# A change to a kernel

A Trainium2 kernel in Tile for eight cores. Each change is traced through the code before it is run; then its result is given, and at the end why.

## The inputs

From the reference program:

~~~python
D_MODEL = 1024
BATCH = 1
SEQ = 1024
DEPTH = 1
HEAD_DIM = 64
NSA_HEADS = 8
NSA_KV_GROUPS = 2
NSA_HPG = NSA_HEADS // NSA_KV_GROUPS
NSA_WIDTH = NSA_HEADS * HEAD_DIM
CMP_BLOCK = 32
CMP_STRIDE = 16
SLC_BLOCK = 64
SLC_TOPK = 16
WIN = 512
FORCE_SCORE = 1.0e4
DIL_HEADS = 8
DIL_WIDTH = DIL_HEADS * HEAD_DIM
DIL_PATTERNS = ((128, 1), (512, 4), (2048, 16))
Q_BLOCK = 128
RMS_EPS = 1e-6
N_ALIBI_HEADS = NSA_HEADS + DIL_HEADS
C_NSA_Q = NSA_WIDTH
C_NSA_KV = 6 * NSA_KV_GROUPS * HEAD_DIM
C_NSA_GATE = 3 * NSA_HEADS
C_NSA_Z = NSA_WIDTH
C_DIL_QKV = 3 * DIL_WIDTH
C_DIL_Z = DIL_WIDTH
C_MERGE = 2 * D_MODEL
C_IN = C_NSA_Q + C_NSA_KV + C_NSA_GATE + C_NSA_Z + C_DIL_QKV + C_DIL_Z + C_MERGE
kernel_name = 'nsa_dilated_hybrid_block'
_drawn_inputs = setup_float32
def setup_float32(seed: int = 0) -> dict:
    key = jax.random.key(0)
    ks = jax.random.split(key, 13)
    hd = HEAD_DIM
    def nrm(k, shape, scale):
        return jax.random.normal(k, shape, jnp.float32) * scale
    return {
        'x': nrm(ks[0], (BATCH, SEQ, D_MODEL), 1.0),
        'norm_g': 1.0 + nrm(ks[1], (DEPTH, D_MODEL), 0.05),
        'w_in': nrm(ks[2], (DEPTH, D_MODEL, C_IN), D_MODEL ** -0.5),
        'cmp_pos_k': nrm(ks[3], (DEPTH, CMP_BLOCK, hd), 0.1),
        'cmp_w1_k': nrm(ks[4], (DEPTH, CMP_BLOCK, hd, hd), (CMP_BLOCK * hd) ** -0.5),
        'cmp_w2_k': nrm(ks[5], (DEPTH, hd, hd), hd ** -0.5),
        'cmp_pos_v': nrm(ks[6], (DEPTH, CMP_BLOCK, hd), 0.1),
        'cmp_w1_v': nrm(ks[7], (DEPTH, CMP_BLOCK, hd, hd), (CMP_BLOCK * hd) ** -0.5),
        'cmp_w2_v': nrm(ks[8], (DEPTH, hd, hd), hd ** -0.5),
        'w_br_nsa': nrm(ks[9], (DEPTH, NSA_WIDTH, D_MODEL), NSA_WIDTH ** -0.5),
        'w_br_dil': nrm(ks[10], (DEPTH, DIL_WIDTH, D_MODEL), DIL_WIDTH ** -0.5),
        'w_out': nrm(ks[11], (DEPTH, D_MODEL, D_MODEL), D_MODEL ** -0.5),
        'final_g': 1.0 + nrm(ks[12], (D_MODEL,), 0.05),
    }
def setup_float32(seed=0):
    import zlib
    import numpy as np
    out = dict(_drawn_inputs(seed))
    spreads = {}
    factors = {'norm_g': 3.587, 'cmp_pos_k': 8.0, 'cmp_w1_k': 3.6, 'cmp_w2_k': 3.553, 'cmp_pos_v': 5.347}
    for name, (base, spread) in spreads.items():
        noise = np.random.default_rng([zlib.crc32(name.encode()), seed]).standard_normal(out[name].shape)
        drawn = base * np.exp(spread * noise) if base else spread * noise
        out[name] = __import__('jax').numpy.asarray(drawn.astype(out[name].dtype))
    for name, factor in factors.items():
        out[name] = (out[name] * factor).astype(out[name].dtype)
    return out
def setup_inputs():
    return {k: jnp.asarray(v).astype(jnp.bfloat16) for k, v in setup_float32(0).items()}
~~~

## The kernel

This version passes the check below.

~~~python
import ml_dtypes
import numpy as np
import concourse.bass as bass
import concourse.tile as tile
from concourse import mybir
BF = mybir.dt.bfloat16
H16 = mybir.dt.float16
F32 = mybir.dt.float32
ACT = mybir.ActivationFunctionType
ALU = mybir.AluOpType
AX = mybir.AxisListType
NEG = -1.0e30
GROUPS = [list(range(8))]
C_KV = 512
C_G = 1280
C_ZN = 1304
C_QD = 1816
C_KD = 2328
C_VD = 2840
C_ZD = 3352
C_MG = 3864
def input_shard_spec():
    return {"x": (None, ("core_a", "core_b", "hbm"), None)}
def _bf(a):
    return np.ascontiguousarray(np.asarray(a, np.float32).astype(ml_dtypes.bfloat16))
def _split3(v):
    v = np.asarray(v, np.float64)
    hi = v.astype(np.float16).astype(np.float64)
    mid = (v - hi).astype(np.float16).astype(np.float64)
    lo = (v - hi - mid).astype(np.float16).astype(np.float64)
    return hi, mid, lo
def _tables():
    s = 2.0 ** (-8.0 * np.arange(1, 17) / 16)
    s = s.astype(np.float32).astype(np.float64)
    pos = np.arange(1024)
    qtab = np.zeros((8, 2, 32, 1024))
    for c in range(8):
        for b in range(2):
            sl = s[2 * c + b]
            parts = _split3(sl)
            vp = _split3(-sl * pos)
            for i in range(3):
                qtab[c, b, i] = parts[i]
                qtab[c, b, 3 + i] = parts[i]
                qtab[c, b, 6 + i] = vp[i]
    def krows(kpos, sel):
        t = np.zeros((35, len(kpos)))
        t[0:3] = (kpos // 128) * 128
        t[3:6] = kpos % 128
        t[6:9] = 1.0
        t[32 + sel] = -64.0
        return t
    ktab = np.stack([krows(pos, 0), krows(pos, 1)])
    ctab = krows(np.arange(64) * 16 + 31, 2)
    q = np.arange(128)[:, None]
    u = np.arange(1024)[None, :]
    def mult(d):
        return (
            ((d >= 0) & (d <= 128)).astype(float)
            + ((d >= 0) & (d <= 512) & (d % 4 == 0))
            + ((d >= 0) & (d % 16 == 0))
        )
    a_dil = np.where(mult(q - (u - 896)) > 0, 0.0, NEG)
    m_dil = mult(u - q)
    masks = np.concatenate([a_dil, m_dil], axis=1)
    h = np.float16
    pair = (np.arange(128)[:, None] % 64 == np.arange(128)[None, :] % 64).astype(np.float32)
    return qtab.astype(h), ktab.astype(h), ctab.astype(h), _bf(masks), np.eye(128).astype(h), pair
DENSE = [[0], [1], [7, 2], [3, 6], [5, 4]]
WINDOW = [[1, 6], [7, 0], [3], [5, 4], [2]]
PE = mybir.EngineType.PE
SP = mybir.EngineType.SP
DVE = mybir.EngineType.DVE
ACTE = mybir.EngineType.Activation
def _layout(b):
    at, banks = {}, []
    for bi, kbs in enumerate(WINDOW if b == 1 else DENSE):
        off = 0
        for kb in kbs:
            r0 = kb - kb % 2
            r1 = min(8, kb + 5) if b == 1 else 8
            r1 += r1 % 2
            at[kb] = (bi, off, r0, r1)
            off += 64 * (r1 - r0)
        lo = 64 if kbs[0] % 2 else 0
        hi = off - (64 if b == 1 and kbs[-1] % 2 == 0 and kbs[-1] + 4 < 8 else 0)
        banks.append((kbs, lo, hi, off))
    return at, banks
def kernel(tc: tile.TileContext, ins: dict, outs: list) -> None:
    nc = tc.nc
    tabs = _tables()
    names = ("qtab_c", "ktab_c", "ctab_c", "masks_c", "eye_c", "pair_c")
    drams = [nc.inline_tensor(t, name=n) for t, n in zip(tabs, names)]
    with (
        tc.sbuf_pool(name="sb", bufs=1) as sb,
        tc.sbuf_pool(name="wk", bufs=2) as wk,
        tc.psum_pool(name="pb", bufs=2) as pb,
        tc.psum_pool(name="pp", bufs=2) as pp,
        tc.psum_pool(name="ps", bufs=2) as ps,
    ):
        _body(tc, nc, ins, outs, drams, sb, wk, pb, pp, ps)
def _body(tc, nc, ins, outs, drams, sb, wk, pb, pp, ps):
    region = tc.manual_schedule(engines={SP, PE})
    region.__enter__()
    x, w_in, out = ins["x"], ins["w_in"], outs[0]
    qtab, ktab, ctab, masks, eye, pair = drams
    wv = w_in[0].rearrange("(kt p) c -> p kt c", p=128)
    xo = sb.tile([128, 1024], BF, name="xo")
    nc.sync.dma_start(out=xo[:], in_=x[0])
    g8 = sb.tile([8, 128], BF, name="g8")
    nc.scalar.dma_start(out=g8[:], in_=ins["norm_g"][0].rearrange("(a b) -> a b", a=8))
    wkv = sb.tile([128, 8, 768], BF, name="wkv", tag="wkv")
    wh = sb.tile([128, 8, 192], BF, name="wh")
    nc.sync.dma_start(out=wkv[:, 0:4, :], in_=wv[:, 0:4, C_KV : C_KV + 768])
    pid = nc.sync.partition_id()
    def hcol(base):
        return bass.ds(base + pid * 64, 64)
    for i, base in enumerate([0, C_QD, C_KD]):
        nc.sync.dma_start(out=wh[:, :, i * 64 : (i + 1) * 64], in_=wv[:, :, hcol(base)])
    nc.sync.dma_start(out=wkv[:, 4:8, :], in_=wv[:, 4:8, C_KV : C_KV + 768])
    mhalf = sb.tile([128, 1], F32, name="mhalf")
    nc.vector.memset(mhalf[:], -0.5)
    ident_t = sb.tile([128, 128], H16, name="ident")
    ident = ident_t[:]
    nc.gpsimd.memset(ident, 1.0)
    nc.gpsimd.affine_select(
        ident, ident, pattern=[[-1, 128]], compare_op=ALU.is_equal, fill=0.0, base=0, channel_multiplier=1
    )
    zb = sb.tile([128, 1024], BF, name="zb")
    nc.vector.memset(zb[:], 0.0)
    junk = sb.tile([128, 1024], BF, name="junk")
    ssq = sb.tile([128, 2], F32, name="ssq")
    nc.scalar.activation(junk[:, 0:512], xo[:, 0:512], ACT.Square, scale=1.0 / 32, accum_out=ssq[:, 0:1])
    nc.vector.tensor_tensor_reduce(
        junk[:, 512:1024], xo[:, 512:1024], xo[:, 512:1024], 1.0 / 1024, 0.0, ALU.mult, ALU.add, ssq[:, 1:2]
    )
    ms = sb.tile([128, 1], F32, name="ms")
    nc.vector.tensor_scalar(ms[:], ssq[:, 0:1], ssq[:, 1:2], 1e-6, ALU.add, ALU.add)
    rstd = sb.tile([128, 1], F32, name="rstd")
    rstd_i = nc.gpsimd.tensor_tensor(rstd[:], ms[:], mhalf[:], ALU.pow)
    diag = sb.tile([128, 128], H16, name="diag")
    nc.vector.tensor_scalar(diag[:], ident, rstd[:], None, ALU.mult)
    gp = ps.tile([128, 512], F32, name="gp", tag="s")
    nc.tensor.matmul(gp[:, 0:8], lhsT=g8[:], rhs=ident[0:8, 0:8], start=True, stop=True)
    gT = sb.tile([128, 8], F32, name="gT")
    nc.vector.tensor_copy(gT[:], gp[:, 0:8])
    xT = sb.tile([128, 8, 128], H16, name="xT")
    for h in range(2):
        tp = pp.tile([128, 4, 128], F32, name="tp", tag="p")
        for i in range(4):
            kt = 4 * h + i
            nc.tensor.matmul(
                tp[:, i, :], lhsT=xo[:, kt * 128 : (kt + 1) * 128], rhs=diag[:], start=True, stop=True
            )
        nc.vector.tensor_tensor(
            xT[:, 4 * h : 4 * h + 2, :],
            tp[:, 0:2, :],
            gT[:, 4 * h : 4 * h + 2].unsqueeze(2).to_broadcast([128, 2, 128]),
            ALU.mult,
        )
        for i in (2, 3):
            nc.scalar.mul(xT[:, 4 * h + i, :], tp[:, i, :], gT[:, 4 * h + i : 4 * h + i + 1])
    wr = sb.tile([128, 8, 67], BF, name="wr")
    wz = sb.tile([128, 8, 128], BF, name="wz")
    qn = sb.tile([128, 1024], H16, name="qn")
    qd = sb.tile([128, 1024], H16, name="qd")
    kd = sb.tile([128, 1024], H16, name="kd")
    kc = sb.tile([128, 64], H16, name="kc")
    ks = sb.tile([128, 1024], H16, name="ks")
    kw = sb.tile([128, 1024], H16, name="kw")
    nc.vector.tensor_copy(qd[64:65, 0:1], xT[64:65, 5, 0:1])
    nc.sync.dma_start(out=qd[64:96, :], in_=qtab[bass.ds(pid, 1), 1].rearrange("a r c -> (a r) c"))
    nc.sync.dma_start(out=kd[64:99, :], in_=ktab[0])
    mk = sb.tile([128, 2048], BF, name="mk")
    nc.sync.dma_start(out=mk[:], in_=masks[:, :])
    a_dil = mk[:, 0:1024]
    m_dil = mk[:, 1024:2048]
    nc.sync.dma_start(out=wr[:, :, 0:64], in_=wv[:, :, hcol(C_VD)])
    for i, col in enumerate([hcol(C_ZN), hcol(C_ZD)]):
        nc.sync.dma_start(out=wz[:, :, i * 64 : (i + 1) * 64], in_=wv[:, :, col])
    wg = wv[:, :, C_G : C_G + 24].rearrange("p kt (b h) -> p kt b h", b=3)
    for b in range(3):
        nc.sync.dma_start(out=wr[:, :, 64 + b : 65 + b], in_=wg[:, :, b, bass.ds(pid, 1)])
    w1 = sb.tile([128, 32, 64], BF, name="w1")
    w2 = sb.tile([128, 64], BF, name="w2")
    pos = sb.tile([32, 128], BF, name="pos")
    nc.sync.dma_start(out=kc[64:99, :], in_=ctab[:, :])
    for i, n in enumerate(("k", "v")):
        p = slice(i * 64, (i + 1) * 64)
        nc.sync.dma_start(out=w1[p, :, :], in_=ins["cmp_w1_" + n][0].rearrange("l d e -> d l e"))
        nc.sync.dma_start(out=w2[p, :], in_=ins["cmp_w2_" + n][0])
        nc.sync.dma_start(out=pos[:, p], in_=ins["cmp_pos_" + n][0])
    nc.sync.dma_start(out=qn[64:96, :], in_=qtab[bass.ds(pid, 1), 0].rearrange("a r c -> (a r) c"))
    nc.sync.dma_start(out=ks[64:99, :], in_=ktab[0])
    nc.sync.dma_start(out=kw[64:99, :], in_=ktab[1])
    wmg = sb.tile([128, 8, 2048], BF, name="wmg")
    for n in (2, 3, 0, 1):
        nc.sync.dma_start(
            out=wmg[:, :, n * 512 : (n + 1) * 512], in_=wv[:, :, C_MG + n * 512 : C_MG + (n + 1) * 512]
        )
    wo = sb.tile([128, 8, 1024], BF, name="wo")
    nc.sync.dma_start(out=wo[:], in_=ins["w_out"][0].rearrange("(kt p) c -> p kt c", p=128))
    xr = sb.tile([128, 2, 512], BF, name="xr")
    fg = sb.tile([128, 512], BF, name="fg")
    for j in range(2):
        p = slice(64 * j, 64 * j + 64)
        c = slice(512 * j, 512 * j + 512)
        nc.sync.dma_start(out=xr[p], in_=x[0, :, c].rearrange("(h i) f -> i h f", h=2))
        nc.sync.dma_start(out=fg[p, :], in_=ins["final_g"][c].partition_broadcast(64))
    pairm = sb.tile([128, 128], F32, name="pairm")
    nc.sync.dma_start(out=pairm[:], in_=pair[:, :])
    a_slc_t = sb.tile([128, 1024], BF, name="a_slc")
    a_win_t = sb.tile([128, 640], BF, name="a_win")
    a_cmp_t = sb.tile([128, 512], BF, name="a_cmp")
    t_diag_t = sb.tile([128, 128], BF, name="t_diag")
    t_far_t = sb.tile([128, 128], BF, name="t_far")
    t_cmp_t = sb.tile([128, 1024], BF, name="t_cmp")
    t_dil_t = sb.tile([128, 1024], BF, name="t_dil")
    a_slc, a_win, a_cmp = a_slc_t[:], a_win_t[:], a_cmp_t[:]
    t_diag, t_far, t_cmp, t_dil = t_diag_t[:], t_far_t[:], t_cmp_t[:], t_dil_t[:]
    def tri(o, i, pattern, op, base, cm):
        nc.gpsimd.affine_select(o, i, pattern=pattern, compare_op=op, fill=NEG, base=base, channel_multiplier=cm)
    def build_masks():
        nc.gpsimd.memset(a_slc[:, 0:896], 0.0)
        nc.gpsimd.memset(a_win[:, 128:512], 0.0)
        tri(a_slc[:, 896:1024], zb[:, 0:128], [[-1, 128]], ALU.is_ge, 0, 1)
        tri(a_win[:, 512:640], zb[:, 0:128], [[-1, 128]], ALU.is_ge, 0, 1)
        tri(a_win[:, 0:128], zb[:, 0:128], [[1, 128]], ALU.is_gt, 0, -1)
        tri(t_diag, zb[:, 0:128], [[1, 128]], ALU.is_ge, 0, -1)
        tri(t_far, zb[:, 0:128], [[-1, 128]], ALU.is_gt, 0, 1)
        for i in range(8):
            tri(a_cmp[:, i * 64 : (i + 1) * 64], zb[:, 0:64], [[-16, 64]], ALU.is_ge, 128 * i - 31, 1)
        tri(t_cmp, zb[:], [[1, 1024]], ALU.is_ge, -31, -16)
        nc.gpsimd.tensor_scalar(t_dil, m_dil, 0.0, NEG, ALU.is_equal, ALU.mult)
    xa = [sb.tile([128, 8, 512], H16, name="xa%d" % i, tag="xa%d" % i) for i in range(2)]
    cT = sb.tile([128, 1056], H16, name="cT")
    vkv = sb.tile([128, 8, 128], H16, name="vkv")
    snd = sb.tile([128, 4, 8, 128], H16, name="snd", tag="snd")
    dump = ps.tile([128, 512], F32, name="dump", tag="s")
    def warm(n):
        for _ in range(n):
            nc.tensor.matmul(dump[:], lhsT=ident, rhs=xo[:, 0:512], start=True, stop=True)
    landed = [xa[0][:], xa[1][:], ks[0:64, :], kw[0:64, :], cT[:, 16:1040], vkv[:]]
    with tc.collective(replica_groups=GROUPS, shared_outs=landed, sems=6) as cc:
        sems = cc.sems
        for h in range(2):
            cc.remote_dma_broadcast_einops(
                xa[h][:],
                xT[:, 4 * h : 4 * h + 4, :].rearrange("p a b -> p (a b)"),
                remote_sem=sems[h],
                repeat="R p f -> S p R f",
            )
        pt4 = [pb.tile([128, 2, 512], F32, name="pt4%d" % i, tag="b") for i in range(2)]
        pv2 = pp.tile([128, 2, 2, 64], F32, name="pv2", tag="p")
        warm(2)
        wvv = wkv[:, :, 384:768].rearrange("p kt (j c) -> p kt j c", j=3)
        for kh in range(2):
            kts = range(4 * kh, 4 * kh + 4)
            for t, j in enumerate((2, 4, 0, 1)):
                for kt in kts:
                    nc.tensor.matmul(
                        pt4[t // 2][:, t % 2, 0:128],
                        lhsT=wkv[:, kt, j * 128 : (j + 1) * 128],
                        rhs=xT[:, kt, :],
                        start=kt == 0,
                        stop=kt == 7,
                        skip_group_check=True,
                    )
            for kt in kts:
                nc.tensor.matmul(
                    pv2[:].rearrange("p b g d -> p b (g d)"),
                    lhsT=xT[:, kt, :],
                    rhs=wvv[:, kt, 0:3:2, :],
                    start=kt == 0,
                    stop=kt == 7,
                    skip_group_check=True,
                )
            warm(4)
        kv4 = sb.tile([128, 4, 128], H16, name="kv4")
        kv2 = sb.tile([128, 2, 2, 64], H16, name="kv2")
        for i in range(2):
            nc.scalar.copy(kv4[:, 2 * i : 2 * i + 2, :], pt4[i][:, :, 0:128])
        nc.vector.tensor_copy(kv2[:], pv2[:])
        def dup(o, i):
            nc.vector.tensor_copy(o, i.unsqueeze(1).to_broadcast([o.shape[0], 4] + list(i.shape[1:])))
        for t in range(2):
            for g in range(2):
                dup(snd[0:64, t, 4 * g : 4 * g + 4, :], kv4[64 * g : 64 * g + 64, t, :])
        for t in range(2):
            for g in range(2):
                dup(snd[64 * t : 64 * t + 64, 2, 4 * g : 4 * g + 4, :], kv4[64 * g : 64 * g + 64, 2 + t, :])
        for g in range(2):
            dup(snd[:, 3, 4 * g : 4 * g + 4, :].rearrange("p h (b d) -> p h b d", b=2), kv2[:, :, g, :])
        for i, (o, src) in enumerate(
            (
                (ks[0:64, :].rearrange("p (r f) -> p r f", r=8), snd[0:64, 0]),
                (kw[0:64, :].rearrange("p (r f) -> p r f", r=8), snd[0:64, 1]),
                (cT[:, 16:1040].rearrange("p (r f) -> p r f", r=8), snd[:, 2]),
                (vkv[:], snd[:, 3]),
            )
        ):
            cc.remote_dma_broadcast_einops(o, src, remote_sem=sems[2 + i], rearrange="R p S f -> S p R f")
        for sem, dst in zip(sems, landed):
            cc.wait_inc(sem, 16, acquire=[dst])
    with tc.issue_after(rstd_i.ins):
        build_masks()
    nc.vector.memset(qd[96:99, :], 0.0)
    pq = [pp.tile([128, 512], F32, name="pq0", tag="p"), ps.tile([128, 512], F32, name="pq1", tag="s")]
    pkd = ps.tile([128, 512], F32, name="pkd", tag="s")
    for kt in range(8):
        for ch in range(2):
            rhs = xa[kt // 4][:, ch * 4 : (ch + 1) * 4, (kt % 4) * 128 : (kt % 4) * 128 + 128]
            nc.tensor.matmul(pq[ch][:], lhsT=wh[:, kt, 0:128], rhs=rhs, start=kt == 0, stop=kt == 7)
        for ch in range(2):
            rhs = xa[kt // 4][:, ch * 4 : (ch + 1) * 4, (kt % 4) * 128 : (kt % 4) * 128 + 128]
            nc.tensor.matmul(
                pkd[ch * 64 : (ch + 1) * 64, :], lhsT=wh[:, kt, 128:192], rhs=rhs, start=kt == 0, stop=kt == 7
            )
    for ch in range(2):
        c = slice(ch * 512, (ch + 1) * 512)
        nc.vector.tensor_scalar(qd[0:64, c], pq[ch][64:128, :], 0.125, None, ALU.mult)
        nc.scalar.copy(kd[0:64, c], pkd[64 * ch : 64 * ch + 64, :])
    for ch in range(2):
        nc.scalar.mul(qn[0:64, ch * 512 : (ch + 1) * 512], pq[ch][0:64, :], 0.125)
    region.__exit__(None, None, None)
    mx = sb.tile([128, 8, 4], F32, name="mx")
    nm = sb.tile([128, 8, 4], H16, name="nm")
    def rowmax(q, k, b, qb, nb, strip, s0):
        st = pb.tile([128, 1024], F32, name="st", tag="b")
        n = nb * 128
        k0 = (qb + 1) * 128 - n
        for c in range(0, n, 512):
            w = min(512, n - c)
            nc.tensor.matmul(
                st[:, c : c + w],
                lhsT=q[0:73, qb * 128 : (qb + 1) * 128],
                rhs=k[0:73, k0 + c : k0 + c + w],
                start=True,
                stop=True,
            )
        scr = wk.tile([128, 1024], BF, name="scr", tag="scr")
        nc.vector.tensor_tensor_reduce(
            scr[:, 0:n],
            st[:, 0:n],
            strip[:, s0 - n : s0],
            1.0 / 64,
            -3.0e38,
            ALU.add,
            ALU.max,
            mx[:, qb, b : b + 1],
        )
    def max_rows(q, b0, nbr, qc):
        rs = slice(4 * qc, 4 * qc + 4)
        m = mx[:, rs, b0 : b0 + nbr]
        nc.vector.scalar_tensor_tensor(nm[:, rs, b0 : b0 + nbr], m, -1.0e27, m, ALU.is_gt, ALU.mult)
        mt = ps.tile([128, 512], F32, name="mt", tag="s")
        for i in range(4):
            nc.tensor.matmul(
                mt[0:nbr, i * 128 : (i + 1) * 128],
                lhsT=nm[:, 4 * qc + i, b0 : b0 + nbr],
                rhs=ident,
                start=True,
                stop=True,
            )
        nc.scalar.copy(q[96 : 96 + nbr, qc * 512 : (qc + 1) * 512], mt[0:nbr, :])
    va = sb.tile([128, 3, 8, 65], H16, name="va")
    vc = sb.tile([64, 65], H16, name="vc")
    nc.gpsimd.memset(va[:, 0:2, :, 64:65], 4.0)
    nc.gpsimd.memset(va[:, 2:3, :, 64:65], 2.0)
    nc.gpsimd.memset(vc[:, 64:65], 4.0)
    for b in range(2):
        nc.gpsimd.tensor_copy(va[:, b, :, 0:64], vkv[:, :, b * 64 : (b + 1) * 64])
    tz = sb.tile([128, 2, 4, 3], F32, name="tz")
    tzT = sb.tile([128, 1024], F32, name="tzT")
    szT = sb.tile([128, 1024], F32, name="szT")
    def row_proj(q4):
        pr = pp.tile([128, 4, 128], F32, name="pr", tag="p")
        for a in range(4):
            for kt in range(8):
                nc.tensor.matmul(
                    pr[:, a, 0:67],
                    lhsT=xa[kt // 4][:, 4 * q4 + a, (kt % 4) * 128 : (kt % 4) * 128 + 128],
                    rhs=wr[:, kt, :],
                    start=kt == 0,
                    stop=kt == 7,
                )
        nc.scalar.copy(va[:, 2, 4 * q4 : 4 * q4 + 4, 0:64], pr[:, :, 0:64])
        for h in range(2):
            for par in range(2):
                nc.scalar.activation(
                    tz[64 * par : 64 * par + 64, h, 2 * q4 : 2 * q4 + 2, :],
                    pr[64 * h : 64 * h + 64, par : par + 3 : 2, 64:67],
                    ACT.Tanh,
                    scale=0.5,
                )
    def z_proj(ch):
        pz = pp.tile([128, 512], F32, name="pz", tag="p")
        for kt in range(8):
            rhs = xa[kt // 4][:, ch * 4 : (ch + 1) * 4, (kt % 4) * 128 : (kt % 4) * 128 + 128]
            nc.tensor.matmul(pz[:], lhsT=wz[:, kt, :], rhs=rhs, start=kt == 0, stop=kt == 7)
        c = slice(ch * 512, (ch + 1) * 512)
        nc.scalar.activation(tzT[:, c], pz[:], ACT.Tanh, scale=0.5)
        nc.vector.scalar_tensor_tensor(szT[:, c], tzT[:, c], 1.0, pz[:], ALU.add, ALU.mult)
    def compress():
        z65 = sb.tile([128, 65], H16, name="z65")
        nc.gpsimd.memset(z65[:], 0.0)
        pst = ps.tile([128, 512], F32, name="pst", tag="s")
        nc.tensor.matmul(pst[:, 0:32], lhsT=pos[:], rhs=ident[0:32, 0:32], start=True, stop=True)
        nc.vector.tensor_copy(cT[:, 0:16], pst[:, 0:16])
        nc.vector.tensor_copy(cT[:, 1040:1056], pst[:, 16:32])
        hp = pb.tile([128, 2, 512], F32, name="hp", tag="b")
        cv = cT[:].rearrange("p (n l) -> p n l", l=16)
        for l in range(-1, 32):
            for s in range(2):
                p = slice(64 * s, 64 * s + 64)
                if l < 0:
                    o, r = hp[p, s, 0:65], z65[p, :]
                elif l < 16:
                    o, r = hp[p, s, 0:64], cv[p, 0:64, l]
                else:
                    o, r = hp[p, s, 1:65], cv[p, 2:66, l - 16]
                nc.tensor.matmul(
                    o, lhsT=w1[p, max(l, 0), :], rhs=r, start=l < 0, stop=l == 31, skip_group_check=True
                )
        cb = sb.tile([128, 2], F32, name="cb")
        hb = sb.tile([128, 63], F32, name="hb")
        for s in range(2):
            p = slice(64 * s, 64 * s + 64)
            nc.vector.tensor_copy(cb[p, :], hp[p, s, 0:65:64])
        for s in range(2):
            p = slice(64 * s, 64 * s + 64)
            nc.vector.tensor_scalar(hb[p], hp[p, s, 1:64], cb[p, 0:1], cb[p, 1:2], ALU.add, ALU.add)
        hsq = sb.tile([128, 63], F32, name="hsq")
        nc.vector.tensor_tensor(hsq[:], hb[:], hb[:], ALU.mult)
        nc.vector.tensor_scalar(hsq[:], hsq[:], 0.044715, 1.0, ALU.mult, ALU.add)
        nc.vector.tensor_tensor(hsq[:], hsq[:], hb[:], ALU.mult)
        ht = sb.tile([128, 63], F32, name="ht")
        nc.scalar.activation(ht[:], hsq[:], ACT.Tanh, scale=0.7978845608028654)
        nc.vector.tensor_scalar(ht[:], ht[:], 0.5, 0.5, ALU.mult, ALU.add)
        hg = sb.tile([128, 63], H16, name="hg")
        nc.vector.tensor_tensor(hg[:], ht[:], hb[:], ALU.mult)
        cp = pb.tile([128, 2, 512], F32, name="cp", tag="b")
        nc.tensor.matmul(cp[0:64, 0, 0:63], lhsT=w2[0:64, :], rhs=hg[0:64, :], start=True, stop=True)
        nc.tensor.matmul(cp[0:63, 1, 0:64], lhsT=hg[64:128, :], rhs=w2[64:128, :], start=True, stop=True)
        nc.vector.memset(kc[0:64, 63:64], 0.0)
        nc.vector.tensor_copy(kc[0:64, 0:63], cp[0:64, 0, 0:63])
        nc.vector.tensor_copy(vc[0:63, 0:64], cp[0:63, 1, 0:64])
    def cmp_max(qc):
        rs = slice(4 * qc, 4 * qc + 4)
        cm = ps.tile([128, 4, 64], F32, name="cm", tag="s")
        for i in range(4):
            qb = 4 * qc + i
            nc.tensor.matmul(
                cm[:, i, :], lhsT=qn[0:73, qb * 128 : (qb + 1) * 128], rhs=kc[0:73, :], start=True, stop=True
            )
        cms = wk.tile([128, 4, 64], F32, name="cms", tag="cms")
        nc.vector.scalar_tensor_tensor(
            cms[:],
            cm[:],
            1.0 / 64,
            a_cmp[:, qc * 256 : (qc + 1) * 256].rearrange("p (a b) -> p a b", a=4),
            ALU.mult,
            ALU.add,
        )
        nc.vector.tensor_reduce(mx[:, rs, 2:3], cms[:], AX.X, ALU.max)
    oacc = sb.tile([128, 2, 4, 64], F32, name="oacc")
    obd = sb.tile([128, 2, 4, 64], H16, name="obd")
    obn = sb.tile([128, 2, 4, 64], H16, name="obn")
    gate_of = {0: 1, 1: 2, 2: 0}
    def halves(t, h):
        return t.rearrange("p (r h i) -> p r h i", h=2, i=64)[:, :, h, :]
    ptd = [sb.tile([128, 2560], BF, name="ptd%d" % i) for i in range(2)]
    ptw = [sb.tile([128, 2560], BF, name="ptw%d" % i) for i in range(2)]
    ptc = [sb.tile([64, 512], BF, name="ptc%d" % i) for i in range(2)]
    for b, tiles in ((0, ptd), (1, ptw)):
        at, banks = _layout(b)
        for t in tiles:
            for bi, (kbs, lo, hi, off) in enumerate(banks):
                if lo:
                    nc.gpsimd.memset(t[:, bi * 512 : bi * 512 + lo], 0.0)
                if hi < off:
                    nc.gpsimd.memset(t[:, bi * 512 + hi : bi * 512 + off], 0.0)
    class Attend:
        def __init__(self, q, k, b, h):
            self.q, self.k, self.b, self.h = q, k, b, h
            self.pt = {0: ptd, 3: ptd, 1: ptw, 2: ptc}[b][h]
            self.at, self.banks = _layout(b)
            if b == 2:
                self.at, self.banks = {0: (0, 0, 0, 8)}, [([0], 0, 512, 512)]
            self.np = 64 if b == 2 else 128
            self.op = None
        def scores(self, bi):
            b, h, np_ = self.b, self.h, self.np
            kbs, lo, hi, _ = self.banks[bi]
            qh = halves(self.q[0:99, :], h)
            if bi % 2 and b != 3:
                sp = pb.tile([128, 512], F32, name="sp2", tag="b")
            else:
                sp = pp.tile([128, 512], F32, name="sp", tag="p")
            for kb in kbs:
                _, off, r0, r1 = self.at[kb]
                if b != 2:
                    off += 64 * (kb - r0)
                    r0 = kb
                    if b == 1:
                        r1 = min(8, kb + 5)
                n = r1 - r0
                so = sp[0:np_, off : off + 64 * n].rearrange("p (r i) -> p r i", i=64)
                nc.tensor.matmul(
                    so, lhsT=self.k[0:99, kb * 128 : kb * 128 + np_], rhs=qh[:, r0:r1, :], start=True, stop=True
                )
                adds = []
                if b == 3:
                    adds.append((0, n, halves(t_dil, h)[:, 0:n, :]))
                elif b == 2:
                    adds.append((0, n, halves(t_cmp, h)))
                else:
                    adds.append((0, 1, t_diag[:, 64 * h : 64 * h + 64].unsqueeze(1)))
                    if b == 1 and kb + 4 < 8:
                        adds.append((n - 1, n, t_far[:, 64 * h : 64 * h + 64].unsqueeze(1)))
                for c0, c1, m in adds:
                    nc.tensor.matmul(
                        so[:, c0:c1, :],
                        lhsT=ident[:, 0:np_],
                        rhs=m,
                        start=False,
                        stop=True,
                        skip_group_check=True,
                    )
            base = bi * 512
            nc.scalar.activation(self.pt[0:np_, base + lo : base + hi], sp[0:np_, lo:hi], ACT.Exp)
            if b == 3:
                for kb in kbs:
                    _, off, r0, r1 = self.at[kb]
                    o = base + off + 64 * (kb - r0)
                    pv = self.pt[:, o : o + 64 * (r1 - kb)].rearrange("p (r i) -> p r i", i=64)
                    nc.vector.tensor_tensor(pv, pv, halves(m_dil, h)[:, 0 : r1 - kb, :], ALU.mult)
        def values(self, j):
            if self.op is None:
                self.op = ps.tile([128, 4, 65], F32, name="op", tag="s")
            kp = 63 if self.b == 2 else 128
            kbs = [kb for kb, (_, _, r0, r1) in self.at.items() if r0 <= 2 * j < r1]
            for wi, kb in enumerate(kbs):
                bi, off, r0, _ = self.at[kb]
                o = 512 * bi + off + 64 * (2 * j - r0)
                v = vc[0:63, :] if self.b == 2 else va[:, {0: 0, 1: 1, 3: 2}[self.b], kb, :]
                nc.tensor.matmul(
                    self.op[:, j, :],
                    lhsT=self.pt[0:kp, o : o + 128],
                    rhs=v,
                    start=wi == 0,
                    stop=wi == len(kbs) - 1,
                )
        def finish(self, first=False, last=False):
            op, b, h = self.op, self.b, self.h
            r = wk.tile([128, 4, 1], F32, name="r", tag="r", bufs=4)
            nc.vector.tensor_scalar(r[:], op[:, :, 64:65], 1e-30, None, ALU.max)
            nc.vector.reciprocal(r[:], r[:])
            rb = r[:].to_broadcast([128, 4, 64])
            if b == 3:
                nc.vector.tensor_tensor(obd[:, h], op[:, :, 0:64], rb, ALU.mult)
                return
            g = gate_of[b]
            nc.vector.scalar_tensor_tensor(r[:], tz[:, h, :, g : g + 1], 1.0, r[:], ALU.add, ALU.mult)
            if first:
                nc.vector.tensor_tensor(oacc[:, h], op[:, :, 0:64], rb, ALU.mult)
            else:
                t = wk.tile([128, 4, 64], F32, name="t", tag="t")
                nc.vector.tensor_tensor(t[:], op[:, :, 0:64], rb, ALU.mult)
                o = obn if last else oacc
                nc.vector.tensor_tensor(o[:, h], oacc[:, h], t[:], ALU.add)
    def transposed(ob, h, p):
        to = ps.tile([128, 4, 128], H16, name="to", tag="s")
        for j in range(4):
            nc.tensor.transpose(to[p, j, :], ob[:, h, j, :], ident)
        return to[p].rearrange("p j (a i) -> p (j a) i", a=2)
    tmg = sb.tile([128, 16, 128], BF, name="tmg")
    smg = sb.tile([128, 16, 128], BF, name="smg")
    def merge_gate(n):
        pm = pp.tile([128, 4, 128], F32, name="pm", tag="p")
        for d in range(4):
            c0 = n * 512 + d * 128
            for kt in range(8):
                nc.tensor.matmul(
                    pm[:, d, :], lhsT=wmg[:, kt, c0 : c0 + 128], rhs=xT[:, kt, :], start=kt == 0, stop=kt == 7
                )
        c = slice(4 * n, 4 * n + 4)
        nc.scalar.activation(tmg[:, c], pm[:], ACT.Tanh, scale=0.5)
        nc.gpsimd.tensor_scalar(smg[:, c], tmg[:, c], 0.5, 0.5, ALU.mult, ALU.add)
    for qb in range(8):
        rowmax(qd, kd, 3, qb, qb + 1, a_dil, 1024)
        if qb % 4 == 3:
            max_rows(qd, 3, 1, qb // 4)
    for h in range(2):
        row_proj(h)
    compress()
    for h in range(2):
        z_proj(h)
    for qb in range(8):
        rowmax(qn, ks, 0, qb, qb + 1, a_slc, 1024)
        rowmax(qn, kw, 1, qb, min(qb + 1, 5), a_win, 640)
        if qb % 4 == 3:
            cmp_max(qb // 4)
            max_rows(qn, 0, 3, qb // 4)
    oTd = sb.tile([128, 8, 128], H16, name="oTd")
    orcd = sb.tile([128, 8, 128], H16, name="orcd")
    oTn = [sb.tile([128, 8, 64], H16, name="oTn%d" % h) for h in range(2)]
    orcn = [sb.tile([128, 8, 64], H16, name="orcn%d" % h) for h in range(2)]
    ya = [sb.tile([128, 8, 512], BF, name="ya%d" % h, tag=("wkv", "snd")[h]) for h in range(2)]
    landed = [orcd[64:128], orcn[0][0:64], orcn[1][0:64], ya[0][:], ya[1][:]]
    wbr = []
    for i, n in enumerate(("nsa", "dil")):
        w = sb.tile([128, 4, 1024], BF, name="wbr_" + n, tag="xa%d" % i)
        nc.sync.dma_start(out=w[:], in_=ins["w_br_" + n][0].rearrange("(j p) c -> p j c", p=128))
        wbr.append(w)
    md = sb.tile([128, 8, 128], H16, name="md")
    with tc.collective(replica_groups=GROUPS, shared_outs=landed, sems=5) as cc:
        sems = cc.sems
        def send(i, o, src):
            cc.remote_dma_broadcast_einops(o, src, remote_sem=sems[i], rearrange="R p S f -> S p R f")
            cc.wait_inc(sems[i], 16, acquire=[o])
        for h in range(2):
            a = Attend(qd, kd, 3, h)
            for bi in range(5):
                a.scores(bi)
            for j in range(4):
                a.values(j)
            a.finish()
            to = transposed(obd, h, slice(64, 128))
            nc.vector.tensor_tensor(oTd[64:128, :, 64 * h : 64 * h + 64], to, halves(szT[64:128, :], h), ALU.mult)
        send(0, orcd[64:128], oTd[64:128])
        for n in (2, 3, 0, 1):
            merge_gate(n)
        def ship(h):
            to = transposed(obn, h, slice(0, 64))
            nc.vector.tensor_tensor(oTn[h][0:64], to, halves(szT[0:64, :], h), ALU.mult)
            send(1 + h, orcn[h][0:64], oTn[h][0:64])
        pd = pb.tile([128, 8, 128], F32, name="pd", tag="b")
        def branch_dil(ds):
            if 0 in ds:
                nc.vector.tensor_copy(orcd[0:64, 1:8:2, :], orcd[64:128, 0:8:2, :])
            for d in ds:
                for j in range(4):
                    nc.tensor.matmul(
                        pd[:, d, :],
                        lhsT=wbr[1][:, j, d * 128 : (d + 1) * 128],
                        rhs=orcd[:, 2 * j + 1, :],
                        start=j == 0,
                        stop=j == 3,
                    )
            d = slice(ds[0], ds[-1] + 1)
            nc.vector.tensor_tensor(md[:, d], pd[:, d], smg[:, 8 + ds[0] : 9 + ds[-1], :], ALU.mult)
        class Tail:
            def __init__(self, h):
                self.h = h
                self.hs = slice(64 * h, 64 * h + 64)
            def stack(self):
                o = orcn[self.h]
                nc.vector.tensor_copy(o[64:128, 0:8:2, :], o[0:64, 1:8:2, :])
            def branch(self):
                self.pn = ps.tile([128, 8, 64], F32, name="pn", tag="s")
                for d in range(8):
                    for j in range(4):
                        nc.tensor.matmul(
                            self.pn[:, d, :],
                            lhsT=wbr[0][:, j, d * 128 : (d + 1) * 128],
                            rhs=orcn[self.h][:, 2 * j, :],
                            start=j == 0,
                            stop=j == 3,
                        )
            def merge(self):
                mt_ = wk.tile([128, 8, 64], H16, name="mt_", tag="mt_")
                self.mT = wk.tile([128, 8, 64], H16, name="mT", tag="mT")
                for d in (slice(0, 4), slice(4, 8)):
                    nc.vector.tensor_tensor(mt_[:, d], self.pn[:, d], smg[:, d, self.hs], ALU.mult)
                    nc.vector.tensor_tensor(self.mT[:, d], mt_[:, d], md[:, d, self.hs], ALU.add)
            def residual(self):
                self.po = pp.tile([128, 512], F32, name="po", tag="p")
                nc.tensor.matmul(
                    self.po[:], lhsT=ident, rhs=xr[:, self.h], start=True, stop=False, skip_group_check=True
                )
            def project(self):
                for kt in range(8):
                    for j in range(2):
                        nc.tensor.matmul(
                            self.po[64 * j : 64 * j + 64, :],
                            lhsT=self.mT[:, kt, :],
                            rhs=wo[:, kt, j * 512 : (j + 1) * 512],
                            start=False,
                            stop=kt == 7,
                            skip_group_check=True,
                        )
            def norm(self):
                h = self.h
                s2 = wk.tile([128, 1], F32, name="s2", tag="s2")
                nc.scalar.activation(
                    junk[:, 512 * h : 512 * h + 512], self.po[:], ACT.Square, scale=1.0 / 32, accum_out=s2[:]
                )
                pq_ = ps.tile([128, 512], F32, name="pq_", tag="s")
                nc.tensor.matmul(pq_[:, 0:1], lhsT=pairm[:], rhs=s2[:], start=True, stop=True)
                m2 = wk.tile([128, 1], F32, name="m2", tag="m2")
                nc.vector.tensor_scalar(m2[:], pq_[:, 0:1], 1e-6, None, ALU.add)
                r2 = wk.tile([128, 1], F32, name="r2", tag="r2")
                nc.gpsimd.tensor_tensor(r2[:], m2[:], mhalf[:], ALU.pow)
                y = wk.tile([128, 512], BF, name="y", tag="y")
                nc.vector.scalar_tensor_tensor(y[:], self.po[:], r2[:], fg[:], ALU.mult, ALU.mult)
                cc.remote_dma_broadcast_einops(
                    ya[h][:], y[:], remote_sem=sems[3 + h], repeat="R p f -> S p R f"
                )
                cc.wait_inc(sems[3 + h], 16, acquire=[ya[h][:]])
            def store(self):
                h = self.h
                ov = out[0].rearrange("(r h i) (j f) -> h j i r f", h=2, i=64, j=2)
                nc.sync.dma_start(out=ov[h, 0], in_=ya[h][0:64])
                nc.scalar.dma_start(out=ov[h, 1], in_=ya[h][64:128])
        with tc.manual_schedule(engines={PE, DVE, ACTE}):
            c, s_, w = ([Attend(qn, k, b, h) for h in range(2)] for k, b in ((kc, 2), (ks, 0), (kw, 1)))
            tl = [Tail(0), Tail(1)]
            c[0].scores(0)
            s_[0].scores(0)
            s_[0].scores(1)
            for j in range(4):
                c[0].values(j)
            c[0].finish(True)
            for bi in (2, 3, 4):
                s_[0].scores(bi)
            for j in range(4):
                w[0].scores(j)
                s_[0].values(j)
            w[0].scores(4)
            s_[0].finish()
            c[1].scores(0)
            branch_dil(range(0, 4))
            s_[1].scores(0)
            w[0].values(0)
            w[0].values(1)
            s_[1].scores(1)
            w[0].values(2)
            w[0].values(3)
            w[0].finish(False, True)
            s_[1].scores(2)
            branch_dil(range(4, 8))
            s_[1].scores(3)
            ship(0)
            for j in range(4):
                c[1].values(j)
            s_[1].scores(4)
            c[1].finish(True)
            for j in range(4):
                w[1].scores(j)
                s_[1].values(j)
            w[1].scores(4)
            s_[1].finish()
            tl[0].stack()
            tl[0].branch()
            tl[0].merge()
            tl[0].residual()
            for j in range(4):
                w[1].values(j)
            w[1].finish(False, True)
            ship(1)
            tl[0].project()
            tl[1].stack()
            tl[1].branch()
            tl[1].residual()
            tl[1].merge()
            tl[0].norm()
            tl[1].project()
            tl[1].norm()
            tl[0].store()
            tl[1].store()
~~~

## The check

Each version is built for the chip and then run in the instruction-level simulator with its race detector on. The run must end, and the outputs must be finite and agree with the reference within bounds. A version can fail by a data race, a semaphore race, a deadlock, NaN or inf, wrong values, a read of memory that it has not written, or a refusal by the build. The simulator fills memory that was never written with NaN and refuses most reads of bytes that still belong to an earlier tile. Tile gives a tile its slot at its first write; tiles of one tag take their slots in the order in which the code first writes them, while other ready work may be reordered; a deadlock over slots is found when the kernel is built.

## Change 1, to the kernel above

~~~diff
--- before.py
+++ after.py
@@ -117,7 +117,6 @@
         return bass.ds(base + pid * 64, 64)
     for i, base in enumerate([0, C_QD, C_KD]):
         nc.sync.dma_start(out=wh[:, :, i * 64 : (i + 1) * 64], in_=wv[:, :, hcol(base)])
-    nc.sync.dma_start(out=wkv[:, 4:8, :], in_=wv[:, 4:8, C_KV : C_KV + 768])
     mhalf = sb.tile([128, 1], F32, name="mhalf")
     nc.vector.memset(mhalf[:], -0.5)
     ident_t = sb.tile([128, 128], H16, name="ident")
@@ -168,7 +167,38 @@
     kc = sb.tile([128, 64], H16, name="kc")
     ks = sb.tile([128, 1024], H16, name="ks")
     kw = sb.tile([128, 1024], H16, name="kw")
-    nc.vector.tensor_copy(qd[64:65, 0:1], xT[64:65, 5, 0:1])
+    dump = ps.tile([128, 512], F32, name="dump", tag="s")
+    def warm(n):
+        for _ in range(n):
+            nc.tensor.matmul(dump[:], lhsT=ident, rhs=xo[:, 0:512], start=True, stop=True)
+    pt4 = [pb.tile([128, 2, 512], F32, name="pt4%d" % i, tag="b") for i in range(2)]
+    pv2 = pp.tile([128, 2, 2, 64], F32, name="pv2", tag="p")
+    wvv = wkv[:, :, 384:768].rearrange("p kt (j c) -> p kt j c", j=3)
+    def kv_half(kh):
+        kts = range(4 * kh, 4 * kh + 4)
+        for t, j in enumerate((2, 4, 0, 1)):
+            for kt in kts:
+                nc.tensor.matmul(
+                    pt4[t // 2][:, t % 2, 0:128],
+                    lhsT=wkv[:, kt, j * 128 : (j + 1) * 128],
+                    rhs=xT[:, kt, :],
+                    start=kt == 0,
+                    stop=kt == 7,
+                )
+        for kt in kts:
+            nc.tensor.matmul(
+                pv2[:].rearrange("p b g d -> p b (g d)"),
+                lhsT=xT[:, kt, :],
+                rhs=wvv[:, kt, 0:3:2, :],
+                start=kt == 0,
+                stop=kt == 7,
+            )
+    warm(2)
+    kv_half(0)
+    warm(2)
+    nc.vector.tensor_copy(wkv[0:1, 4, 0:1], dump[0:1, 0:1])
+    warm(8)
+    nc.sync.dma_start(out=wkv[:, 4:8, :], in_=wv[:, 4:8, C_KV : C_KV + 768])
     nc.sync.dma_start(out=qd[64:96, :], in_=qtab[bass.ds(pid, 1), 1].rearrange("a r c -> (a r) c"))
     nc.sync.dma_start(out=kd[64:99, :], in_=ktab[0])
     mk = sb.tile([128, 2048], BF, name="mk")
@@ -236,10 +266,6 @@
     cT = sb.tile([128, 1056], H16, name="cT")
     vkv = sb.tile([128, 8, 128], H16, name="vkv")
     snd = sb.tile([128, 4, 8, 128], H16, name="snd", tag="snd")
-    dump = ps.tile([128, 512], F32, name="dump", tag="s")
-    def warm(n):
-        for _ in range(n):
-            nc.tensor.matmul(dump[:], lhsT=ident, rhs=xo[:, 0:512], start=True, stop=True)
     landed = [xa[0][:], xa[1][:], ks[0:64, :], kw[0:64, :], cT[:, 16:1040], vkv[:]]
     with tc.collective(replica_groups=GROUPS, shared_outs=landed, sems=6) as cc:
         sems = cc.sems
@@ -250,32 +276,35 @@
                 remote_sem=sems[h],
                 repeat="R p f -> S p R f",
             )
-        pt4 = [pb.tile([128, 2, 512], F32, name="pt4%d" % i, tag="b") for i in range(2)]
-        pv2 = pp.tile([128, 2, 2, 64], F32, name="pv2", tag="p")
-        warm(2)
-        wvv = wkv[:, :, 384:768].rearrange("p kt (j c) -> p kt j c", j=3)
-        for kh in range(2):
-            kts = range(4 * kh, 4 * kh + 4)
-            for t, j in enumerate((2, 4, 0, 1)):
-                for kt in kts:
+        pq = [pp.tile([128, 512], F32, name="pq0", tag="p"), ps.tile([128, 512], F32, name="pq1", tag="s")]
+        pkd = ps.tile([128, 512], F32, name="pkd", tag="s")
+        nc.vector.memset(qd[96:99, :], 0.0)
+        def xcols(ch, kt):
+            return xa[kt // 4][:, ch * 4 : (ch + 1) * 4, (kt % 4) * 128 : (kt % 4) * 128 + 128]
+        def q_half(ch, kh):
+            for kt in range(4 * kh, 4 * kh + 4):
+                nc.tensor.matmul(pq[ch][:], lhsT=wh[:, kt, 0:128], rhs=xcols(ch, kt), start=kt == 0, stop=kt == 7)
+        def k_half(kh):
+            for kt in range(4 * kh, 4 * kh + 4):
+                for ch in range(2):
                     nc.tensor.matmul(
-                        pt4[t // 2][:, t % 2, 0:128],
-                        lhsT=wkv[:, kt, j * 128 : (j + 1) * 128],
-                        rhs=xT[:, kt, :],
+                        pkd[ch * 64 : (ch + 1) * 64, :],
+                        lhsT=wh[:, kt, 128:192],
+                        rhs=xcols(ch, kt),
                         start=kt == 0,
                         stop=kt == 7,
-                        skip_group_check=True,
                     )
-            for kt in kts:
-                nc.tensor.matmul(
-                    pv2[:].rearrange("p b g d -> p b (g d)"),
-                    lhsT=xT[:, kt, :],
-                    rhs=wvv[:, kt, 0:3:2, :],
-                    start=kt == 0,
-                    stop=kt == 7,
-                    skip_group_check=True,
-                )
-            warm(4)
+        k_half(0)
+        q_half(0, 0)
+        q_half(1, 0)
+        k_half(1)
+        q_half(0, 1)
+        kv_half(1)
+        q_half(1, 1)
+        for ch in range(2):
+            c = slice(ch * 512, (ch + 1) * 512)
+            nc.scalar.copy(kd[0:64, c], pkd[64 * ch : 64 * ch + 64, :])
+            nc.vector.tensor_scalar(qd[0:64, c], pq[ch][64:128, :], 0.125, None, ALU.mult)
         kv4 = sb.tile([128, 4, 128], H16, name="kv4")
         kv2 = sb.tile([128, 2, 2, 64], H16, name="kv2")
         for i in range(2):
@@ -304,22 +333,6 @@
             cc.wait_inc(sem, 16, acquire=[dst])
     with tc.issue_after(rstd_i.ins):
         build_masks()
-    nc.vector.memset(qd[96:99, :], 0.0)
-    pq = [pp.tile([128, 512], F32, name="pq0", tag="p"), ps.tile([128, 512], F32, name="pq1", tag="s")]
-    pkd = ps.tile([128, 512], F32, name="pkd", tag="s")
-    for kt in range(8):
-        for ch in range(2):
-            rhs = xa[kt // 4][:, ch * 4 : (ch + 1) * 4, (kt % 4) * 128 : (kt % 4) * 128 + 128]
-            nc.tensor.matmul(pq[ch][:], lhsT=wh[:, kt, 0:128], rhs=rhs, start=kt == 0, stop=kt == 7)
-        for ch in range(2):
-            rhs = xa[kt // 4][:, ch * 4 : (ch + 1) * 4, (kt % 4) * 128 : (kt % 4) * 128 + 128]
-            nc.tensor.matmul(
-                pkd[ch * 64 : (ch + 1) * 64, :], lhsT=wh[:, kt, 128:192], rhs=rhs, start=kt == 0, stop=kt == 7
-            )
-    for ch in range(2):
-        c = slice(ch * 512, (ch + 1) * 512)
-        nc.vector.tensor_scalar(qd[0:64, c], pq[ch][64:128, :], 0.125, None, ALU.mult)
-        nc.scalar.copy(kd[0:64, c], pkd[64 * ch : 64 * ch + 64, :])
     for ch in range(2):
         nc.scalar.mul(qn[0:64, ch * 512 : (ch + 1) * 512], pq[ch][0:64, :], 0.125)
     region.__exit__(None, None, None)
@@ -385,13 +398,16 @@
                     stop=kt == 7,
                 )
         nc.scalar.copy(va[:, 2, 4 * q4 : 4 * q4 + 4, 0:64], pr[:, :, 0:64])
+        t3 = wk.tile([128, 4, 3], F32, name="t3", tag="t3")
+        nc.scalar.activation(t3[:], pr[:, :, 64:67], ACT.Tanh, scale=0.5)
         for h in range(2):
             for par in range(2):
-                nc.scalar.activation(
+                nc.gpsimd.tensor_scalar(
                     tz[64 * par : 64 * par + 64, h, 2 * q4 : 2 * q4 + 2, :],
-                    pr[64 * h : 64 * h + 64, par : par + 3 : 2, 64:67],
-                    ACT.Tanh,
-                    scale=0.5,
+                    t3[64 * h : 64 * h + 64, par : par + 3 : 2, :],
+                    1.0,
+                    None,
+                    ALU.add,
                 )
     def z_proj(ch):
         pz = pp.tile([128, 512], F32, name="pz", tag="p")
@@ -554,14 +570,17 @@
         def finish(self, first=False, last=False):
             op, b, h = self.op, self.b, self.h
             r = wk.tile([128, 4, 1], F32, name="r", tag="r", bufs=4)
-            nc.vector.tensor_scalar(r[:], op[:, :, 64:65], 1e-30, None, ALU.max)
-            nc.vector.reciprocal(r[:], r[:])
+            if b in (0, 1):
+                nc.vector.reciprocal(r[:], op[:, :, 64:65])
+            else:
+                nc.vector.tensor_scalar(r[:], op[:, :, 64:65], 1e-30, None, ALU.max)
+                nc.vector.reciprocal(r[:], r[:])
             rb = r[:].to_broadcast([128, 4, 64])
             if b == 3:
                 nc.vector.tensor_tensor(obd[:, h], op[:, :, 0:64], rb, ALU.mult)
                 return
             g = gate_of[b]
-            nc.vector.scalar_tensor_tensor(r[:], tz[:, h, :, g : g + 1], 1.0, r[:], ALU.add, ALU.mult)
+            nc.vector.scalar_tensor_tensor(r[:], r[:], 1e30, tz[:, h, :, g : g + 1], ALU.min, ALU.mult)
             if first:
                 nc.vector.tensor_tensor(oacc[:, h], op[:, :, 0:64], rb, ALU.mult)
             else:
@@ -637,8 +656,6 @@
             send(1 + h, orcn[h][0:64], oTn[h][0:64])
         pd = pb.tile([128, 8, 128], F32, name="pd", tag="b")
         def branch_dil(ds):
-            if 0 in ds:
-                nc.vector.tensor_copy(orcd[0:64, 1:8:2, :], orcd[64:128, 0:8:2, :])
             for d in ds:
                 for j in range(4):
                     nc.tensor.matmul(
@@ -668,12 +685,13 @@
                             start=j == 0,
                             stop=j == 3,
                         )
-            def merge(self):
-                mt_ = wk.tile([128, 8, 64], H16, name="mt_", tag="mt_")
-                self.mT = wk.tile([128, 8, 64], H16, name="mT", tag="mT")
-                for d in (slice(0, 4), slice(4, 8)):
-                    nc.vector.tensor_tensor(mt_[:, d], self.pn[:, d], smg[:, d, self.hs], ALU.mult)
-                    nc.vector.tensor_tensor(self.mT[:, d], mt_[:, d], md[:, d, self.hs], ALU.add)
+            def merge(self, a):
+                if a == 0:
+                    self.mt_ = wk.tile([128, 8, 64], H16, name="mt_", tag="mt_")
+                    self.mT = wk.tile([128, 8, 64], H16, name="mT", tag="mT")
+                d = slice(4 * a, 4 * a + 4)
+                nc.vector.tensor_tensor(self.mt_[:, d], self.pn[:, d], smg[:, d, self.hs], ALU.mult)
+                nc.vector.tensor_tensor(self.mT[:, d], self.mt_[:, d], md[:, d, self.hs], ALU.add)
             def residual(self):
                 self.po = pp.tile([128, 512], F32, name="po", tag="p")
                 nc.tensor.matmul(
@@ -728,16 +746,17 @@
                 w[0].scores(j)
                 s_[0].values(j)
             w[0].scores(4)
+            nc.vector.tensor_copy(orcd[0:64, 1:8:2, :], orcd[64:128, 0:8:2, :])
             s_[0].finish()
             c[1].scores(0)
             branch_dil(range(0, 4))
-            s_[1].scores(0)
             w[0].values(0)
             w[0].values(1)
-            s_[1].scores(1)
+            s_[1].scores(0)
             w[0].values(2)
             w[0].values(3)
             w[0].finish(False, True)
+            s_[1].scores(1)
             s_[1].scores(2)
             branch_dil(range(4, 8))
             s_[1].scores(3)
@@ -750,20 +769,22 @@
                 w[1].scores(j)
                 s_[1].values(j)
             w[1].scores(4)
-            s_[1].finish()
             tl[0].stack()
             tl[0].branch()
-            tl[0].merge()
-            tl[0].residual()
+            s_[1].finish()
             for j in range(4):
                 w[1].values(j)
             w[1].finish(False, True)
+            tl[0].merge(0)
+            tl[0].residual()
             ship(1)
+            tl[0].merge(1)
             tl[0].project()
+            tl[1].residual()
             tl[1].stack()
             tl[1].branch()
-            tl[1].residual()
-            tl[1].merge()
+            tl[1].merge(0)
+            tl[1].merge(1)
             tl[0].norm()
             tl[1].project()
             tl[1].norm()
~~~

### Trace

1. The diff, hunk by hunk.
 - The SP load of `wkv[:, 4:8, :]` leaves its early place.
 - The one-element `tensor_copy` into `qd[64:65, 0:1]` goes. `dump`, `warm`, `pt4`, `pv2` and `kv_half` move ahead of the collective. A one-element copy from `dump` into `wkv[0:1, 4, 0:1]` now precedes the delayed load. The `skip_group_check` flags go.
 - Inside the first collective, `pq`, `pkd`, `xcols`, `q_half` and `k_half` appear, with `kv_half(1)` among them. The drains to `kd` and `qd` move inside too, and the old projection block after the collective goes.
 - `row_proj` gains `t3` (pool `wk`, tag `t3`) and a GpSimd add of 1 into `tz`.
 - `finish` skips the max for branches 0 and 1, and clamps with `ALU.min` at 1e30.
 - The `orcd[0:64, 1:8:2, :]` copy leaves `branch_dil` for the main sequence. `merge` takes an index, and the tail is reordered.

2. The delayed load. In order: `warm(2)`, `kv_half(0)`, `warm(2)`, then `nc.vector.tensor_copy(wkv[0:1, 4, 0:1], dump[0:1, 0:1])`, `warm(8)`, then the SP DMA into `wkv[:, 4:8, :]`. Could this close a cycle? SP waits for the DVE copy (a write after a write). DVE waits for the PE warm matmuls. PE needs `wkv[:, 0:4, :]`, `xo`, `ident` and `xT`, whose SP loads stand earlier in the SP order. `kv_half(0)` uses kt 0 to 3 only. `kv_half(1)` uses kt 4 to 7 and follows the load in the code. The copied element is finite and the DMA overwrites it. No cycle.

3. Slots before and in the first collective. Tag `s` has two one-bank slots, first written by `gp`, `dump`, `pkd` (in `k_half(0)`), then `pq[1]` (in `q_half(1, 0)`). `pkd` takes `gp`'s slot after the `gT` copy. `pq[1]` takes `dump`'s after `warm(8)`, and no later `warm` remains. Tag `p`: `tp`, `tp`, `pv2`, `pq[0]`; each of the last two replaces a drained `tp`. Tag `b`: the two `pt4` tiles, of two banks each. Everything has a place.

4. Accumulation across halves. `pt4[t // 2][:, t % 2, 0:128]` gives t = 0, 1, 2, 3 a bank each, since one `[512]` fp32 row is 2 KiB. `pv2` has its own bank, and `dump` is another. The Trainium skill's PSUM page says that a `first_mm` clears the bank within the written quadrants, so none of these groups clears another. The two `pkd` halves lie on partitions 0-63 and 64-127, different quadrants. Each group starts at kt = 0 and stops at kt = 7, in ascending order. Dropping the skip flags exposes no overlapping open group.

5. The reads of `xa`. Who writes `xa[0]` before `k_half(0)` reads it? The writers are the broadcasts of all eight cores: `cc.remote_dma_broadcast_einops(xa[h][:], ..., remote_sem=sems[h], repeat="R p f -> S p R f")`. Each core fills one of eight column blocks at every receiver. The receiver learns of arrival through
 `for sem, dst in zip(sems, landed): cc.wait_inc(sem, 16, acquire=[dst])`.
 That loop is untouched context and still stands at the end of the `with`, after the `ks`, `kw`, `cT` and `vkv` sends.

6. The new code between these, run by hand. `k_half(0)`, kt = 0, ch = 0 reads `xcols(0, 0)` = `xa[0][:, 0:4, 0:128]`, the blocks of cores 0 to 3. ch = 1 reads `xa[0][:, 4:8, 0:128]`, those of cores 4 to 7. A middle trip, `q_half(1, 0)` with kt = 3, reads `xa[0][:, 4:8, 384:512]`. The last, `q_half(1, 1)` with kt = 7, reads `xa[1][:, 4:8, 384:512]`. All 32 projection matmuls precede both `wait_inc` calls that acquire `xa[0]` and `xa[1]`. In the earlier version they stood after the `with`, hence after the acquires.

7. Does anything else order them? PE program order places the reads after `warm(8)`, which follows only local work. `sems[0]` and `sems[1]` are named elsewhere only by the sends. Could the local broadcast act as the writer of `xa`? At most that ties the reads to this core's own send; the other seven blocks are written by other cores. The acquire now follows the reads in trace order, so a dependence between them can only hold the acquire behind the reads. The Trainium skill's DMA page states that data has landed only once the full semaphore count has arrived, and here no matmul waits for that count. So remote writes and PE reads of the same SBUF bytes are unordered.

8. How it shows. Between `xT` and the first read of `xa`, PE runs the 20 matmuls of `kv_half(0)`, the second `warm(2)`, a DVE round trip and eight 512-column warm matmuls. That is several microseconds, about a transfer's length. The data may well be there when PE reads, but by timing alone. A late block instead gives NaN-filled bytes, and the later remote write is still unordered with the read. The race holds either way.

9. `row_proj` and `finish`. `t3` holds tanh of the three gate columns, and GpSimd reads it from SBUF, not PSUM. `tz` becomes tanh + 1, and `scalar_tensor_tensor(r, r, 1e30, tz, ALU.min, ALU.mult)` gives r times that, the old product. The add moves between partition halves when h differs from par. The Trainium skill does not say whether GpSimd input and output starts may differ this way; nothing is claimed from it. Branches 0 and 1 always include the diagonal key with a row-maximum shift, so their denominators are above zero. Branch 2 keeps its 1e-30 floor.

10. `orcd`. `send(0, orcd[64:128], ...)` already acquires it.

11. The tail slots. Tag `s`: the `op` of `s_[1]` and `pn` of tail 0 occupy both slots. `s_[1].finish()` frees the first for `w[1]`'s `op`; its finish frees that for `to` in `ship(1)`. `merge(1)` frees `pn` before tail 1's `pn`. DVE's order is finish, finish, `merge(0)`, the `to` multiply, `merge(1)`, with PE's `project` after. Tag `p` gives the two `po` tiles a slot each, and `pd` leaves one slot of tag `b` for `sp2`. No loop appears.

12. Weighing. The certain fault is the first one met in execution: the projections read `xa[0]` and `xa[1]` ahead of the waits that acquire them, on every schedule. The forecast is a data race on `xa`, between the peers' remote writes and the PE reads. Second is a read of unwritten, NaN-filled bytes if the transfer is late. The remaining edits trace clean apart from the unanswered GpSimd partition shift.

Verdict before the run: it fails with a data race (chance of passing: 7 in 100).

### Result

The version failed with a data race.

~~~text
concourse.bass_interp.WorkerRaceCondition: Worker process crashed during simulation: 1 (exit code 1)
Worker 1 raised bass_rust.RaceCondition: Multi-core race on xa0_252: prior op issued by core 0, current op issued by core 0 (detected on core 0)
READ(xa0_252) without proper synchronization with prior op WRITE(xa0_252) that updates collective_0_88 to 2, but this READ only waited on collective_0_88 >= 0.
Prior Instruction I-260 :  PL RemoteDMABroadcastHostgenTriggerAnt wait:S[monotonic_255]>=R[Pool_monotonic_255_cnt] out=[dt.float16@xa0_252_set:[[4096, 128], [1, 4096]]] in=[dt.float16@xT_144_set:[[1024, 128], [1, 512]]] contiguous_bytes=1024 remote_sem=101 remote_sem_name=collective_0_88 local_sem_update=SyncUpdate(sync_type='semaphore', id=120, ant_name='DMAHOSTGEN1_88', update_mode='sem-add-imm', update_value=16, update_reg=None) src_stride_d=0 src_stride_i=262144 src_stride_j=0 dst_stride_s=1024 dst_stride_i=262144 dst_stride_j=0 dim_i=128 dim_j=1 dst_shared=False cce=0 cce_dtype=0 replica_ [cut]
Current Instruction I-266 :  PE Matmult wait:S[DMAHOSTGEN1_88]>=16 out=[dt.float32@pkd_264_set:[[512, 64], [1, 512]]] in=[dt.float16@xa0_252_set:[[4096, 128], [512, 4], [1, 128]], dt.bfloat16@wh_116_set+128:[[1536, 128], [1, 64]]] start_tensor_calc=True stop_tensor_calc=False tile_size=(128, 64) tile_position=(0, 0) ldweights=False  layer=timed_kernel
Prior Instruction Traceback:
File "kernel.py", line 101, in kernel
_body(tc, nc, ins, outs, drams, sb, wk, pb, pp, ps)
File "kernel.py", line 273, in _body
cc.remote_dma_broadcast_einops(
~~~

## Trying a fix

Steps 5 to 7 found it. The PE `Matmult` into `pkd_264_set` reads `xa0_252` having waited on `collective_0_88 >= 0`. Its only printed wait, `DMAHOSTGEN1_88`>=16, follows core 0's own send, `I-260`. The repair must put both `xa` acquires before `k_half(0)`.

~~~diff
--- before.py
+++ after.py
@@ -277,4 +277,5 @@
                 repeat="R p f -> S p R f",
             )
+            cc.wait_inc(sems[h], 16, acquire=[xa[h][:]])
         pq = [pp.tile([128, 512], F32, name="pq0", tag="p"), ps.tile([128, 512], F32, name="pq1", tag="s")]
         pkd = ps.tile([128, 512], F32, name="pkd", tag="s")
@@ -330,6 +331,6 @@
         ):
             cc.remote_dma_broadcast_einops(o, src, remote_sem=sems[2 + i], rearrange="R p S f -> S p R f")
-        for sem, dst in zip(sems, landed):
-            cc.wait_inc(sem, 16, acquire=[dst])
+        for i in range(2, 6):
+            cc.wait_inc(sems[i], 16, acquire=[landed[i]])
     with tc.issue_after(rstd_i.ins):
         build_masks()
~~~

Each `xa` half is now acquired right after its send, so every projection matmul waits for 16, two from each of eight senders. Each semaphore is still announced once. PE now waits for peers before `kv_half(1)`, but their `xa` sends need `xT`, not the projections, so no cycle arises. A hidden fault could remain in the dropped group-check flags, the GpSimd partition shift or the reordered tail; their slots and order trace clean, so a pass is likely. Chance of passing: 84 in 100.

The patched version passed the check.

The pass confirms that the acquires before `k_half(0)` cure the race and hide no second fault from this check, though the patched version was not run on a chip. No run tested either hunk alone. That both acquires must precede `k_half(0)` was too strict: it reads only `xa[0]`, and `xa[1]` is first read in `k_half(1)`, so its acquire need only stand before that. In PE order `kv_half(1)` needs no peer data but follows `k_half(0)`, which now waits for all senders. The second collective already acquires its buffers before reading them, so no other place needs mending.

## Why change 1 failed

The rule comes from the tools: `cc.wait_inc` executes nothing by default, and of the accesses of the `acquire=` buffers only the later ones wait for the count. In the first kernel the projections stood after the loop `for sem, dst in zip(sems, landed):`, which protected them.

On a chip this would do harm too (not run): seven of the eight blocks come from other cores, nothing makes PE wait for them, and the Trainium skill's DMA page says that only the full count means all data landed. A late peer leaves stale bytes in the projections.

The trace in hindsight. Steps 5 to 7 decided it. Step 12 forecast the race with the peers' writes, but the reported pair is core 0's own broadcast write and core 0's own read, so the wait on the local send does not order even the core's own block.

Step 2 is false where it says "`ident` and `xT`, whose SP loads": `ident` is built by `nc.gpsimd.memset` and `affine_select`, and `xT` is computed on Vector and Scalar. Its finding of no cycle still holds.

Recounted and right: 20 matmuls in `kv_half(0)`, 32 projections.

Step 8's transfer time and NaN outcome were guesses, not run. Step 12's second fault, late data, is absent from the patched version, where the reads wait for 16. Its pass also settles, for the simulator only, step 9's open partition-shift doubt.

To carry over. When reads of a broadcast's destination move into a collective or within one, check that a `cc.wait_inc` acquiring that buffer stands earlier in the code than the first read; a wait on the core's own send does not cover its peers' blocks.
